# A change to a kernel

A Trainium2 kernel in Tile for eight cores. Each change is traced through the code before it is run; then its result is given, and at the end why.

## The inputs

From the reference program:

~~~python
D_MODEL = 2048
BATCH = 1
SEQ = 256
DEPTH = 2
N_MIXERS = 2
N_MLSTM = (DEPTH + 1) // 2
N_FOX = DEPTH // 2
MLSTM_HEADS = 4
MLSTM_DQK = D_MODEL // (2 * MLSTM_HEADS)
MLSTM_DV = D_MODEL // MLSTM_HEADS
MLSTM_QK = MLSTM_HEADS * MLSTM_DQK
MLSTM_V = MLSTM_HEADS * MLSTM_DV
MLSTM_IN = 2 * MLSTM_QK + 2 * MLSTM_V + 2 * MLSTM_HEADS
MLSTM_CHUNK = 64
GATE_SOFTCAP = 15.0
FOX_HEAD_DIM = 128
FOX_HEADS = D_MODEL // FOX_HEAD_DIM
FOX_IN = 3 * D_MODEL + FOX_HEADS
Q_BLOCK = 128
FFN_MULT = 256
D_FF = ((8 * D_MODEL + 3 * FFN_MULT - 1) // (3 * FFN_MULT)) * FFN_MULT
EPS = 1e-6
kernel_name = "hybrid_mlstm_fox_adaln_trunk"
_drawn_inputs = setup_float32
def setup_float32(seed: int = 0) -> dict:
    key = jax.random.key(0)
    ks = jax.random.split(key, 20)
    f32 = jnp.float32
    nrm = lambda k, shape, s: jax.random.normal(k, shape, f32) * s
    x = nrm(ks[0], (BATCH, SEQ, D_MODEL), 1.0)
    c = nrm(ks[1], (BATCH, D_MODEL), 1.0)
    ada_w = nrm(ks[2], (DEPTH, D_MODEL, 6 * D_MODEL), 0.5 * D_MODEL ** -0.5)
    ada_b = nrm(ks[3], (DEPTH, 6 * D_MODEL), 0.02)
    norm_mix_w = 1.0 + nrm(ks[4], (DEPTH, D_MODEL), 0.05)
    norm_ffn_w = 1.0 + nrm(ks[5], (DEPTH, D_MODEL), 0.05)
    mlstm_w_in = nrm(ks[6], (N_MLSTM, D_MODEL, MLSTM_IN), D_MODEL ** -0.5)
    b_i = nrm(ks[7], (N_MLSTM, MLSTM_HEADS), 0.1)
    b_f = jnp.linspace(3.0, 6.0, MLSTM_HEADS, dtype=f32)[None, :] + nrm(ks[8], (N_MLSTM, MLSTM_HEADS), 0.1)
    mlstm_b_gates = jnp.concatenate([b_i, b_f], axis=-1)
    mlstm_norm_w = 1.0 + nrm(ks[9], (N_MLSTM, MLSTM_V), 0.05)
    mlstm_w_out = nrm(ks[10], (N_MLSTM, MLSTM_V, D_MODEL), MLSTM_V ** -0.5)
    fox_w_in = nrm(ks[11], (N_FOX, D_MODEL, FOX_IN), D_MODEL ** -0.5)
    fox_b_f = 4.0 + nrm(ks[12], (N_FOX, FOX_HEADS), 0.5)
    fox_w_out = nrm(ks[13], (N_FOX, D_MODEL, D_MODEL), D_MODEL ** -0.5)
    ffn_w_gate_up = nrm(ks[14], (DEPTH, D_MODEL, 2 * D_FF), D_MODEL ** -0.5)
    ffn_w_down = nrm(ks[15], (DEPTH, D_FF, D_MODEL), D_FF ** -0.5)
    final_norm_w = 1.0 + nrm(ks[16], (D_MODEL,), 0.05)
    return {"x": x, "c": c, "ada_w": ada_w, "ada_b": ada_b,
            "norm_mix_w": norm_mix_w, "norm_ffn_w": norm_ffn_w,
            "mlstm_w_in": mlstm_w_in, "mlstm_b_gates": mlstm_b_gates,
            "mlstm_norm_w": mlstm_norm_w, "mlstm_w_out": mlstm_w_out,
            "fox_w_in": fox_w_in, "fox_b_f": fox_b_f, "fox_w_out": fox_w_out,
            "ffn_w_gate_up": ffn_w_gate_up, "ffn_w_down": ffn_w_down,
            "final_norm_w": final_norm_w}
def setup_float32(seed=0):
    import zlib
    import numpy as np
    out = dict(_drawn_inputs(seed))
    spreads = {}
    factors = {'norm_mix_w': 3.048, 'mlstm_norm_w': 6.476, 'fox_b_f': 82.288}
    for name, (base, spread) in spreads.items():
        noise = np.random.default_rng([zlib.crc32(name.encode()), seed]).standard_normal(out[name].shape)
        drawn = base * np.exp(spread * noise) if base else spread * noise
        out[name] = __import__('jax').numpy.asarray(drawn.astype(out[name].dtype))
    for name, factor in factors.items():
        out[name] = (out[name] * factor).astype(out[name].dtype)
    return out
def setup_inputs():
    return {k: jnp.asarray(v).astype(jnp.bfloat16) for k, v in setup_float32(0).items()}
~~~

## The kernel

This version passes the check below. Parts that the changes do not touch are left out, as marked.

~~~python
from concourse import mybir
import concourse.bass as bass
BF = mybir.dt.bfloat16
F32 = mybir.dt.float32
ACT = mybir.ActivationFunctionType
ALU = mybir.AluOpType
AX = mybir.AxisListType
ALLC = ("core_a", "core_b", "hbm")
GROUPS = [list(range(8))]
D = 2048
T = 128
EPS = 1e-6
WINDOW = 1.1e6
DMA_RATE = 310.0
SLACK = 150.0
CLOCKS = {}
LAG = 9000.0
LAG_END = 12000.0
W8 = 7
W6 = 4
W5 = 8
BIG = 1e30
def input_shard_spec():
    return {
        "norm_mix_w": (None, ALLC),
        "norm_ffn_w": (None, ALLC),
        "final_norm_w": (ALLC,),
        "mlstm_norm_w": (None, ALLC),
        "mlstm_w_out": (None, None, ALLC),
        "fox_w_out": (None, None, ALLC),
        "fox_b_f": (None, ALLC),
        "ffn_w_down": (None, ALLC, None),
    }
def kernel(tc, ins, outs):
    nc = tc.nc
    out = outs[0]
    pid = nc.sync.partition_id()
    head = pid // 2
    pid_s = nc.scalar.partition_id()
    pid_v = nc.vector.partition_id()
    from contextlib import ExitStack
    with ExitStack() as es:
        cp = es.enter_context(tc.sbuf_pool(name="const", bufs=1))
        w8 = es.enter_context(tc.sbuf_pool(name="w8", bufs=W8))
        w6 = es.enter_context(tc.sbuf_pool(name="w6", bufs=W6))
        w5 = es.enter_context(tc.sbuf_pool(name="w5", bufs=W5))
        gp = es.enter_context(tc.sbuf_pool(name="gat", bufs=5))
        wk = es.enter_context(tc.sbuf_pool(name="work", bufs=2))
        pp = es.enter_context(tc.psum_pool(name="pp", bufs=8))
        es.enter_context(tc.manual_schedule(engines={mybir.EngineType.PE, mybir.EngineType.DVE, mybir.EngineType.Activation, mybir.EngineType.Pool}))
        TE = nc.tensor
        U16 = mybir.dt.uint16
        clk = {"pe": 0.0, "dve": 0.0, "act": 0.0, "pool": 0.0}
        done = {}
        lastuse = {}
        banks = []
        def key(ap):
            return ap.tensor.name if hasattr(ap, "tensor") else ap.name
        def ready_at(keys, eng):
            t = 0.0
            for k in keys:
                if k in done:
                    e = done[k]
                    t = max(t, e[0] + (110.0 if e[1] == eng else 180.0))
            return t
        def note(eng, outs_, ins_, dur, chained=True):
            ko, ki = [key(o) for o in outs_], [key(i) for i in ins_]
            t = max(clk[eng], ready_at(ki, eng) if chained else 0.0, max([0.0] + [slot_free.get(k, 0.0) for k in ko]))
            clk[eng] = t + dur
            for k in ko:
                done[k] = (t + dur, eng)
            for k in ki + ko:
                lastuse[k] = max(lastuse.get(k, 0.0), t + dur)
        slot_free = {}
        class Eng:
            def __init__(self, e, nm):
                self.e, self.nm = e, nm
            def __getattr__(self, op):
                f = getattr(self.e, op)
                if op in ("dma_start", "preload_act_table_set"):
                    return f
                def call(*a_, **k_):
                    o = [k_["out"]] if "out" in k_ else [a_[0]]
                    if k_.get("accum_out") is not None:
# ... lines 85 to 105 left out
        V, S, P = Eng(nc.vector, "dve"), Eng(nc.scalar, "act"), Eng(nc.gpsimd, "pool")
        def mm(out_, lhsT, rhs, start, stop):
            n = 1
            for d in rhs.shape[1:]:
                n *= d
            note("pe", [out_], [lhsT, rhs], max(26.0, n * 0.516) * (4 if rhs.dtype == F32 else 1))
            TE.matmul(out_, lhsT=lhsT, rhs=rhs, start=start, stop=stop)
        def tr(out_, in_):
            note("pe", [out_], [in_], 66.0)
            TE.transpose(out_, in_, ident_b[:])
        def psum(shape, nm, dt=F32):
            t = pp.tile(shape, dt, name=nm, tag="ps")
            k = key(t[:])
            if len(banks) >= 8:
                slot_free[k] = lastuse.get(banks[-8], 0.0) + 150.0
            banks.append(k)
            return t
        def need(*tiles, w=(), c=()):
            return (tiles, w, c)
        hist = []
        def wdma(dst, src, nbytes):
            i = nc.sync.dma_start(out=dst, in_=src)
            tot = nbytes
            for prev, pb in reversed(hist):
                tot += pb
                if tot > WINDOW:
                    tc.add_manual_dep(
                        i.ins, prev.ins.name,
                        mybir.DependencyInfo(mybir.DependencyClass.Sync, mybir.DependencyReason.DATA),
                        reason="weight stream window")
                    break
            hist.append((i, nbytes))
# ... lines 138 to 140 left out
        def sent(dst, src):
            ks = key(src)
            t = max(clk["pool"], done[ks][0]) + 200.0
            clk["pool"] = t
            busy = 1300.0 if any(l_[4] is None or l_[4] > t for l_ in loads) else 0.0
            remote.append(t)
            remote.sort()
            done[key(dst)] = (t + 2500.0 + busy, "dma")
        BUFS = {"w8": W8, "w6": W6, "w5": W5}
        def reg(nm, tag, nbytes, uses):
            load_ix[nm] = len(loads)
            n = tag_n.get(tag, 0)
            tag_n[tag] = n + 1
            loads.append([nm, tag, nbytes / DMA_RATE, n, None])
            left[nm] = uses
        def rel(nm):
            left[nm] -= 1
            if left[nm] == 0:
                freed.setdefault(loads[load_ix[nm]][1], []).append(clk["pe"] + 1000.0)
# ... lines 160 to 178 left out
        def load256(view, nm, step=2):
            t = w8.tile([128, 16, 256], BF, name=nm, tag="w8")
            for q in range(0, 16, step):
                wdma(t[:, q:q + step, :], view[:, q:q + step, :], 128 * step * 512)
            reg(nm, "w8", 128 * 16 * 512, 1 if nm[:3] == "ada" else 2)
            return t, nm
        ada_v = ins["ada_w"].rearrange("l (k p) (q c n) -> l q p k c n", p=128, q=6, c=8)
        gu_v = ins["ffn_w_gate_up"].rearrange("l (k p) (s n) -> l s p k n", p=128, s=2)
        def ada_view(l, q):
            return ada_v[l, q][:, :, bass.ds(pid, 1), :].rearrange("p k c n -> p k (c n)")
        wts = {}
        def load_ada(l, q, step=2):
            wts[f"ada{l}{q}"] = load256(ada_view(l, q), f"ada{l}{q}", step)
        crow = cp.tile([16, 128], BF, name="crow")
        S.dma_start(out=crow[:], in_=ins["c"].rearrange("b (k p) -> (b k) p", p=128))
        S.preload_act_table_set("natural_log_exp_and_others")
        load_ada(0, 1, 8)
        rows = cp.tile([28, 128], BF, name="rows")
# ... lines 197 to 200 left out
        S.dma_start(out=rows[24:28, :], in_=ins["norm_mix_w"].rearrange("l (f p) -> (l f) p", p=128))
        load_ada(0, 0, 8)
        xf = w8.tile([128, 2, 2048], BF, name="xf", tag="w8")
        def load_x(h):
            wdma(xf[:, h, :], ins["x"][0, h * 128:(h + 1) * 128, :], 128 * 4096)
            reg(f"xf{h}", "w8" if h == 0 else "", 128 * 4096, 1)
        load_x(0)
        rows2 = cp.tile([8, 128], BF, name="rows2")
        x_in = cp.tile([128, 2, 256], BF, name="x_in")
        bg_bc = cp.tile([128, 8], BF, name="bg_bc")
        bf_bc = cp.tile([128, 2], BF, name="bf_bc")
        def small_loads():
            nc.sync.dma_start(out=bg_bc[:], in_=ins["mlstm_b_gates"][0:1, :].to_broadcast([128, 8]))
            nc.sync.dma_start(out=x_in[:], in_=ins["x"][0].rearrange("(h t) n -> t h n", t=128)[:, :, bass.ds(pid * 256, 256)])
            nc.sync.dma_start(out=rows2[0:4, :], in_=ins["norm_ffn_w"].rearrange("l (f p) -> (l f) p", p=128))
            nc.sync.dma_start(out=rows2[4:6, :], in_=ins["final_norm_w"].rearrange("(f p) -> f p", p=128))
            nc.sync.dma_start(out=rows2[6:8, :], in_=ins["mlstm_norm_w"].rearrange("l (f p) -> (l f) p", p=128))
            nc.sync.dma_start(out=bf_bc[:], in_=ins["fox_b_f"][0:1, :].to_broadcast([128, 2]))
        ident_f = cp.tile([128, 128], F32, name="ident_f")
        ident_b = cp.tile([128, 128], BF, name="ident_b")
        ones_f = cp.tile([128, 128], F32, name="ones_f")
        ones_b = cp.tile([128, 128], BF, name="ones_b")
        zeros_f = cp.tile([128, 128], F32, name="zeros_f")
        triu = cp.tile([128, 128], F32, name="triu")
        mask_st = cp.tile([128, 128], F32, name="mask_st")
        mask_qk = cp.tile([128, 128], F32, name="mask_qk")
        epsc = cp.tile([128, 1], F32, name="epsc")
        wd5 = [cp.tile([128, 2048], BF, name=f"wd5{l}") for l in range(2)]
        V.memset(ones_f[:], 1.0)
        V.memset(zeros_f[:], 0.0)
        P.affine_select(out=ident_f[:], in_=ones_f[:], pattern=[[1, 128]], compare_op=ALU.is_equal, fill=0.0, base=0, channel_multiplier=-1)
# ... lines 232 to 236 left out
        P.affine_select(out=triu[:], in_=ones_f[:], pattern=[[1, 128]], compare_op=ALU.is_ge, fill=0.0, base=0, channel_multiplier=-1)
        P.affine_select(out=mask_st[:], in_=zeros_f[:], pattern=[[1, 128]], compare_op=ALU.is_ge, fill=BIG, base=0, channel_multiplier=-1)
        P.affine_select(out=mask_qk[:], in_=zeros_f[:], pattern=[[-1, 128]], compare_op=ALU.is_ge, fill=BIG, base=0, channel_multiplier=1)
        wi = ins["mlstm_w_in"][0].rearrange("(k p) n -> p k n", p=128)
        wts["wq0"] = load256(wi[:, :, bass.ds(head * 256, 256)], "wq0")
        wg = cp.tile([128, 16, 8], BF, name="wg")
        small_loads()
        wdma(wg[:], wi[:, :, 6144:6152], 128 * 16 * 64)
        reg("wg0", "", 128 * 16 * 256, 2)
        wts["wg0"] = (wg, "wg0")
        wts["wk0"] = load256(wi[:, :, bass.ds(head * 256 + 1024, 256)], "wk0")
        load_x(1)
        wts["wv0"] = load256(wi[:, :, bass.ds(pid * 256 + 2048, 256)], "wv0")
        wts["wo0"] = load256(wi[:, :, bass.ds(pid * 256 + 4096, 256)], "wo0")
        load_ada(0, 2)
        wts["wout0"] = load256(ins["mlstm_w_out"][0].rearrange("(k p) n -> p k n", p=128), "wout0")
        load_ada(0, 4)
        load_ada(0, 3)
        def load_ffn(l):
            X = [w6.tile([128, 4, 768], BF, name=f"gx{l}{k4}", tag="w6") for k4 in range(4)]
            Y = [w5.tile([128, 4, 640], BF, name=f"gy{l}{k4}", tag="w5") for k4 in range(4)]
# ... lines 258 to 260 left out
                    def cols_(s_, c0, cn):
                        return gu_v[l, s_][:, k, bass.ds(pid * 704 + c0, cn)]
# ... lines 263 to 278 left out
            for q in range(4):
                t = w5.tile([128, 5, 512], BF, name=f"dn{l}{q}", tag="w5")
# ... lines 281 to 289 left out
        wfg = cp.tile([128, 16, 2], BF, name="wfg")
# ... lines 291 to 303 left out
        ccol = cp.tile([128, 16], F32, name="ccol")
        V.tensor_copy(ccol[:], pc_[:])
        ce = wk.tile([128, 16], F32, name="ce")
# ... lines 307 to 309 left out
        cs = cp.tile([128, 16], BF, name="cs")
# ... lines 311 to 313 left out
        cols = cp.tile([128, 36], F32, name="cols")
        V.tensor_copy(cols[:, 0:28], pt[:])
        def c_fin(f):
            return cols[:, 32 + f:33 + f]
        def c_mn(f):
            return cols[:, 34 + f:35 + f]
        mods = {}
        def ada(l, q):
# ... lines 322 to 327 left out
            m = cp.tile([128, 2], F32, name=f"mod{l}{q}")
            V.tensor_add(m[:], ps[:], cols[:, 6 * l + q:6 * l + q + 13:12])
            mods[l, q] = m
            if q in (1, 4):
                s_ = cp.tile([128, 2], F32, name=f"scl{l}{q}")
# ... lines 333 to 336 left out
        def first_residual():
            pt2 = psum([128, 8], "pt_rows2", BF)
            TE.transpose(pt2[:], rows2[:], ident_b[0:8, 0:8])
            V.tensor_copy(cols[:, 28:36], pt2[:])
            for h in range(2):
                px = psum([128, 2, 128], f"px{h}", BF)
                for f in range(2):
                    tr(px[:, f, :], x_in[:, h, f * 128:(f + 1) * 128])
                xt = wk.tile([128, 2, 128], F32, name=f"x{h}", tag=f"xs{h}")
                V.tensor_copy(xt[:], px[:])
                xs.append(xt)
        hilo = {}
        FB = 130
        UW = 264
        def gather(dst, src, h, raw=False):
            db, sb = (dst[:], src[:]) if raw else (dst[:].bitcast(U16), src[:].bitcast(U16))
            with tc.collective(replica_groups=GROUPS, shared_outs=[dst[:]], sems=1, stream=f"h{h}") as cc:
                (recv,) = cc.sems
                inc = cc.remote_dma_broadcast_einops(db, sb, remote_sem=recv, repeat="R p f -> S p R f")
                sent(dst[:], src[:])
                cc.wait_inc(recv, inc, acquire=[dst[:]])
        def rsqrt(dst, src, n, shape, nm):
            t = wk.tile(shape, F32, name=nm, tag=f"rsq{shape[1]}")
            S.activation(t[:], src, ACT.Ln, bias=epsc[:, 0:1], scale=1.0 / n)
            S.activation(dst, t[:], ACT.Exp, scale=-0.5)
        def r_col(ss, h, nm):
            r = wk.tile([128, 1], F32, name=f"r{nm}", tag=f"r{h}")
            rsqrt(r[:], ss[:], D, [128, 1], f"rc{nm}")
            return r
        def r_bc(ss, h, nm):
            ps = psum([128, 128], f"rps{nm}")
            mm(ps[:], ss[:, 0:1].to_broadcast([128, 128]), ident_f[:], True, True)
            rb = wk.tile([128, 128], F32, name=f"rb{nm}", tag=f"rb{h}")
            rsqrt(rb[:], ps[:], D, [128, 128], f"rbt{nm}")
            return rb
        def ss_of(G, nm):
            ss = wk.tile([128, 1], F32, name=f"ss{nm}", tag="ss", bufs=4)
            V.tensor_reduce(ss[:], G[:, :, 260:262].bitcast(F32).rearrange("p a b -> p (a b)"), axis=AX.X, op=ALU.add)
            return ss
        def square(h, xt, nm):
            sq = wk.tile([128, 2, 128], BF, name=f"sq{nm}", tag="T5", bufs=12)
            S.activation(sq[:], xt[:], ACT.Square)
            return sq
        def sumsq(sq, nm):
            ps = psum([128, 1], f"ssps{nm}")
            for f in range(2):
                mm(ps[:], sq[:, f, :], ones_b[:, 0:1], f == 0, f == 1)
            return ps
        def urhs(G):
            return lambda k, n: G[:, k // 2, (k % 2) * FB:(k % 2) * FB + n]
        def send_u(h, l, qs_, qh, nm):
# ... lines 388 to 390 left out
            U = wk.tile([128, UW], BF, name=f"U{nm}", tag="U")
# ... lines 392 to 400 left out
            G = gp.tile([128, 8, UW], BF, name=f"G{nm}", tag="G")
            gather(G, U, h)
            yield need(G)
            return G
        def proj(rhss, h, wfn, nm, ntile=2):
            n = 129 if h == 0 else 128
            if len(rhss) == 2:
                ps = [psum([128, 1, n], f"pp{nm}{j}") for j in range(2)]
                for i, rf in enumerate(rhss):
                    for j in range(2):
                        for k in range(16):
                            mm(ps[j][:, 0, :], wfn(j, k), rf(k, n), k == 0 and i == 0, k == 15 and i == 1)
                        yield need(*(hilo[h] if i == 0 and j == 1 else ()))
                return ps
            ps = psum([128, ntile, n], f"pp{nm}")
            for j in range(ntile):
                for k in range(16):
                    mm(ps[:, j, :], wfn(j, k), rhss[0](k, n), k == 0, k == 15)
                if j < ntile - 1:
                    yield need()
            return ps
        def evac(ps, h, rb, shw, nm, ntile=2):
            t = wk.tile([128, ntile, 128], F32, name=f"pt{nm}", tag="T1", bufs=9)
            parts = [(ps, slice(0, ntile))] if not isinstance(ps, list) else [(ps[j], slice(j, j + 1)) for j in range(2)]
            for p_, sl in parts:
                m_ = sl.stop - sl.start
                if h == 0:
                    S.copy(shw[:, sl].unsqueeze(2), p_[:, :, 128:129])
                V.tensor_mul(t[:, sl, :], p_[:, :, 0:128], rb[:].unsqueeze(1).to_broadcast([128, m_, 128]))
            return t
        def residual(h, ps, gmod, nm):
            xt = wk.tile([128, 2, 128], F32, name=f"x{nm}", tag=f"xs{h}")
            for f in range(2):
                V.scalar_tensor_tensor(xt[:, f, :], ps[:, f, :], gmod[:, f:f + 1], xs[h][:, f, :],
                                       op0=ALU.mult, op1=ALU.add)
            xs[h] = xt
        def out_proj(h, l, rt, rhs_fn):
            yield need(rt, w=[f"wout{l}"], c=[lambda: (l, 2) in mods])
            w = wts[f"wout{l}"][0]
            ps = psum([128, 2, 128], f"op{l}{h}")
            for f in range(2):
                for k in range(16):
                    mm(ps[:, f, :], w[:, k, f * 128:(f + 1) * 128], rhs_fn(k), k == 0, k == 15)
                if f == 0:
                    yield need()
            rel(f"wout{l}")
            residual(h, ps, mods[l, 2], f"o{l}{h}")
        def sigm(src, nbias, shape, ps_, nm):
            e = wk.tile(shape, F32, name=nm, tag="T5", bufs=12)
            S.activation(e[ps_], src, ACT.Exp, bias=nbias, scale=-1.0)
            S.activation(e[ps_], e[ps_], ACT.Ln, bias=1.0)
            S.activation(e[ps_], e[ps_], ACT.Exp, scale=-1.0)
            return e
        shws = {}
        def ffn(l, h):
            G = yield from send_u(h, l, 4, 3, f"f{l}{h}")
            rf = urhs(G)
            ss = ss_of(G, f"f{l}{h}")
            A = wk.tile([128, 6, 128], BF, name=f"A{l}{h}", tag=f"A{h}", bufs=1)
            P.memset(A[0:64, 5, :], 0.0)
            if h == 0:
                shws[l] = cp.tile([128, 6, 2], F32, name=f"shwf{l}", tag="shwf")
                shws[l, 'n'] = cp.tile([128, 6], F32, name=f"nshwf{l}", tag="nshwf")
# ... lines 464 to 466 left out
            X, Y = wts[f"gu{l}"]
            for n_, j in enumerate((0, 1, 5, 2, 3, 4)):
# ... lines 469 to 479 left out
                t = wk.tile([128, nt, 128], F32, name=f"t{l}{h}{j}", tag="T1", bufs=9)
# ... lines 481 to 501 left out
                def gated(j=j, t=t, e=e, gs=gs, us=us, nt=nt):
                    sg = wk.tile([128, 128], F32, name=f"sg{l}{h}{j}", tag="T5", bufs=12)
                    V.scalar_tensor_tensor(sg[us, :], t[gs, 0, :], shw[gs, j, 0:1], e[gs, :], op0=ALU.add, op1=ALU.mult)
                    V.scalar_tensor_tensor(A[us, j, :], t[us, nt - 1, :], shw[us, j, nt - 1:nt], sg[us, :], op0=ALU.add, op1=ALU.mult)
# ... lines 506 to 509 left out
            Dt = wk.tile([128, 16, 128], BF, name=f"D{l}{h}", tag="big4", bufs=2)
# ... lines 511 to 520 left out
            E = gp.tile([128, 8, 256], BF, name=f"E{l}{h}", tag="G")
# ... lines 522 to 533 left out
        xT = [wk.tile([128, 16, 128], BF, name=f"xT{h}", tag="big4", bufs=2) for h in range(2)]
        UHL = {}
        x_ss = []
        def x_rows(h):
            for k4 in range(4):
                px = psum([128, 4, 128], f"pxt{h}{k4}", BF)
                for i in range(4):
                    k = k4 * 4 + i
                    tr(px[:, i, :], xf[:, h, k * 128:(k + 1) * 128])
                (V.tensor_copy if k4 % 2 == 0 else S.copy)(xT[h][:, k4 * 4:k4 * 4 + 4, :], px[:])
        def x_sumsq(h):
            sqj = gp.tile([128, 2048], BF, name=f"sqj{h}", tag="G")
            ss = wk.tile([128, 1], F32, name=f"ssx{h}", tag="ss", bufs=4)
            S.activation(sqj[:], xf[:, h, :], ACT.Square, accum_out=ss[:])
            x_ss.append(ss)
        def start():
            GSs = []
            for i, q in enumerate((1, 0)):
                yield need(w=[f"ada0{q}"])
                ada(0, q)
                GSt = cp.tile([128, 8, 2], F32, name=f"GS{q}")
                gather(GSt, mods[0, q], i, raw=True)
                GSs.append(GSt)
            GS, GH = GSs
# ... lines 558 to 560 left out
            UH = [gp.tile([128, 16, 130], BF, name=f"UH{h}", tag="G") for h in range(2)]
            UL = [gp.tile([128, 16, 130], BF, name=f"UL{h}", tag="G") for h in range(2)]
            def sk(k):
                return GS[:, k // 2, k % 2:k % 2 + 1]
            def hi(h, k, eng):
                if eng is S:
                    S.activation(UH[h][:, k, 0:128], xT[h][:, k, :], ACT.Copy, scale=sk(k))
                else:
                    V.tensor_scalar_mul(UH[h][:, k, 0:128], xT[h][:, k, :], sk(k))
            def lo(h, k):
                V.scalar_tensor_tensor(UL[h][:, k, 0:128], xT[h][:, k, :], sk(k), UH[h][:, k, 0:128], op0=ALU.mult, op1=ALU.subtract)
            def lo_pool(h, k):
                xs_ = wk.tile([128, 2, 128], F32, name=f"xs{k}", tag="T1", bufs=9)
                P.tensor_mul(xs_[:], xT[h][:, k:k + 2, :], GS[:, k // 2, :].unsqueeze(2).to_broadcast([128, 2, 128]))
                P.tensor_sub(UL[h][:, k:k + 2, 0:128], xs_[:], UH[h][:, k:k + 2, 0:128])
            def col(t, h):
                return t[h][:, :, 128:129].rearrange("p (a b) c -> p a (b c)", b=2)
# ... lines 578 to 602 left out
        st = {}
        def bf_out(t, h, shw, nm, tag, lo=False):
            o = wk.tile([128, 2, 128], BF, name=f"o{nm}", tag=tag, bufs=1)
            for j in range(2):
                S.activation(o[:, j, :], t[:, j, :], ACT.Identity, bias=shw[:, j:j + 1])
            if not lo:
                return o
            l_ = wk.tile([128, 2, 128], BF, name=f"l{nm}", tag=tag + "l", bufs=1)
            for j in range(2):
                V.scalar_tensor_tensor(l_[:, j, :], t[:, j, :], shw[:, j:j + 1], o[:, j, :], op0=ALU.add, op1=ALU.subtract)
            return o, l_
        def to_rows(vT, nm):
            pv = psum([128, 2, 128], f"pv{nm}", BF)
            for j in range(2):
                tr(pv[:, j, :], vT[:, j, :])
            v = wk.tile([128, 256], BF, name=f"v{nm}", tag=f"v{nm[1]}", bufs=1)
            V.tensor_copy(v[:], pv[:].rearrange("p a b -> p (a b)"))
            return v
        def gates_mm(h, rf, wgt, ng, shgt, bias, rcol, nm):
            ps = psum([128, 2, ng], f"gps{nm}")
            for k in range(16):
                mm(ps[:, 0, :], rf(k, 128), wgt[:, k, :], k == 0, k == 15)
            if h == 0:
                for k in range(16):
                    mm(ps[:, 1, :], rf(k, 129)[:, 128:129].to_broadcast([128, 128]), wgt[:, k, :], k == 0, k == 15)
                V.tensor_add(shgt[:], ps[:, 1, :], bias)
            g = wk.tile([128, ng], F32, name=f"g{nm}", tag=f"g{ng}")
            V.scalar_tensor_tensor(g[:], ps[:, 0, :], rcol[:, 0:1], shgt[:], op0=ALU.mult, op1=ALU.add)
            return g
        shq0 = cp.tile([128, 4, 2], F32, name="shq0")
        nsho = cp.tile([128, 2], F32, name="nsho")
        shg0 = cp.tile([128, 8], F32, name="shg0")
        def wl(w):
            return lambda j, k: w[:, k, j * 128:(j + 1) * 128]
        def mlstm(h):
            yield need(c=[lambda: h in UHL and (h == 0 or (0, "v") in st)])
            uh, ul, uht, ult = UHL[h]
            hilo[h] = (ult,)
            yield need(uht, w=["wq0"])
            ps = yield from proj([uh, ul], h, wl(wts["wq0"][0]), f"q0{h}")
            rel("wq0")
            yield need(x_ss[h])
            rb, rcol = r_bc(x_ss[h], h, f"x{h}"), r_col(x_ss[h], h, f"x{h}")
            q = bf_out(evac(ps, h, rb, shq0[:, 0, :], f"q0{h}"), h, shq0[:, 0, :], f"q0{h}", f"q{h}", lo=True)
            yield need(w=["wg0"])
            g8 = gates_mm(h, uh, wts["wg0"][0], 8, shg0, bg_bc[:], rcol, f"g0{h}")
            g2c = wk.tile([128, 2], F32, name=f"g2c{h}", tag="g2c")
            V.tensor_copy(g2c[:], g8[:, bass.ds(pid_v // 2, 2, 4)])
            e1 = wk.tile([128, 2], F32, name=f"ge{h}", tag="ge")
            S.activation(e1[:], g2c[:], ACT.Exp, scale=-2.0 / 15.0)
            V.tensor_scalar_add(e1[:], e1[:], 1.0)
            e2 = wk.tile([128, 2], F32, name=f"ge2{h}", tag="ge2")
            V.reciprocal(e2[:], e1[:])
            lg = wk.tile([128, 2], F32, name=f"lg{h}", tag=f"lg{h}", bufs=1)
            V.tensor_scalar(lg[:], e2[:], 30.0, -15.0, op0=ALU.mult, op1=ALU.add)
            e3 = wk.tile([128, 1], F32, name=f"ge3{h}", tag="ge3")
            S.activation(e3[:], lg[:, 1:2], ACT.Exp, scale=-1.0)
            nlf = wk.tile([128, 1], F32, name=f"nlf{h}", tag=f"nlf{h}", bufs=1)
            S.activation(nlf[:], e3[:], ACT.Ln, bias=1.0)
            st[h, "nlf"] = nlf
            yield need(w=["wk0"])
            ps = yield from proj([uh, ul], h, wl(wts["wk0"][0]), f"k0{h}")
            rel("wk0")
            st[h, "k"] = bf_out(evac(ps, h, rb, shq0[:, 1, :], f"k0{h}"), h, shq0[:, 1, :], f"k0{h}", f"k{h}", lo=True)
            yield need(nlf)
            pc = psum([128, 2, 128], f"pc{h}")
            bc = lambda t: t[:, 0:1].to_broadcast([128, 128])
            mm(pc[:, 0, :], bc(lg), ident_f[:], True, False)
            if h == 1:
                mm(pc[:, 0, :], bc(st[0, "nlf"]), ones_f[:], False, False)
            mm(pc[:, 0, :], bc(nlf), triu[:], False, True)
            if h == 1:
                mm(pc[:, 1, :], bc(st[0, "nlf"]), ones_f[:], True, False)
            mm(pc[:, 1, :], bc(nlf), triu[:], h == 0, True)
            M = wk.tile([128, 128], F32, name=f"M{h}", tag=f"M{h}", bufs=1)
            V.tensor_tensor_scan(M[:], zeros_f[:], pc[:, 0, :], 0.0 if h == 0 else st[0, "M"][:, 127:128],
                                 op0=ALU.max, op1=ALU.max)
            st[h, "M"] = M
            pa = psum([128, 1], f"pa{h}")
            if h == 1:
                mm(pa[:], ones_f[:], st[0, "nlf"][:, 0:1], True, False)
            mm(pa[:], triu[:], nlf[:, 0:1], h == 0, True)
            ac = wk.tile([128, 1], F32, name=f"ac{h}", tag=f"ac{h}", bufs=1)
            V.tensor_add(ac[:], lg[:, 0:1], pa[:])
            st[h, "a"] = ac
            Mm = wk.tile([128, 128], F32, name=f"Mm{h}", tag="T5", bufs=12)
            V.tensor_add(Mm[:], M[:], mask_st[:])
            nb = wk.tile([128, 128], F32, name=f"nb{h}", tag="T5", bufs=12)
            V.tensor_sub(nb[:], pc[:, 1, :], M[:])
            emm = wk.tile([128, 128], F32, name=f"emm{h}", tag="T5", bufs=12)
            S.activation(emm[:], nb[:], ACT.Exp)
            yield need(*q, *st[h, "k"])
            Ps = []
            for s in range(h + 1):
                ps = psum([128, 128], f"sc{h}{s}")
                for j in range(2):
                    for i, (a_, b_) in enumerate(((0, 0), (0, 1), (1, 0))):
                        mm(ps[:], st[s, "k"][a_][:, j, :], q[b_][:, j, :], j == 0 and i == 0, j == 1 and i == 2)
                E1 = wk.tile([128, 128], F32, name=f"E{h}{s}", tag="T5", bufs=12)
                S.activation(E1[:], (Mm if s == h else M)[:], ACT.Exp, bias=st[s, "a"][:, 0:1], scale=-1.0)
                Pm = wk.tile([128, 128], BF, name=f"P{h}{s}", tag="T5", bufs=12)
                V.scalar_tensor_tensor(Pm[:], ps[:], 1.0 / 16.0, E1[:], op0=ALU.mult, op1=ALU.mult)
                Ps.append(Pm)
            yield need(w=["wv0"])
            ps = yield from proj([uh], h, wl(wts["wv0"][0]), f"v0{h}")
            rel("wv0")
            vT = bf_out(evac(ps, h, rb, shq0[:, 2, :], f"v0{h}"), h, shq0[:, 2, :], f"v0{h}", "vT")
            yield need(w=["wo0"])
            pso = yield from proj([uh], h, wl(wts["wo0"][0]), f"o0{h}")
            rel("wo0")
            to = evac(pso, h, rb, shq0[:, 3, :], f"o0{h}")
            if h == 0:
                V.tensor_scalar_mul(nsho[:], shq0[:, 3, :], -1.0)
            oe = wk.tile([128, 2, 128], F32, name=f"oe{h}", tag="T1", bufs=9)
            for j in range(2):
                S.activation(oe[:, j, :], to[:, j, :], ACT.Exp, bias=nsho[:, j:j + 1], scale=-1.0)
            og = wk.tile([128, 2, 128], F32, name=f"og{h}", tag="T1", bufs=9)
            S.activation(og[:], oe[:], ACT.Ln, bias=1.0)
            S.activation(og[:], og[:], ACT.Exp, scale=-1.0)
            yield need(vT)
            st[h, "v"] = to_rows(vT, f"0{h}")
            yield need(*Ps)
            pn = psum([128, 3, 128], f"pn{h}")
            for s in range(h + 1):
                mm(pn[:, 2, :], ones_b[:], Ps[s][:], s == 0, s == h)
            for j in range(2):
                for s in range(h + 1):
                    mm(pn[:, j, :], st[s, "v"][:, j * 128:(j + 1) * 128], Ps[s][:], s == 0, s == h)
            af = wk.tile([128, 128], F32, name=f"af{h}", tag="T5", bufs=12)
            S.activation(af[:], pn[:, 2, :], ACT.Abs)
            V.tensor_max(af[:], af[:], emm[:])
            ar = wk.tile([128, 128], F32, name=f"ar{h}", tag="T5", bufs=12)
            S.activation(ar[:], af[:], ACT.Ln)
            S.activation(ar[:], ar[:], ACT.Exp, scale=-1.0)
            hs = wk.tile([128, 2, 128], F32, name=f"hs{h}", tag="T1", bufs=9)
            V.tensor_mul(hs[:], pn[:, 0:2, :], ar[:].unsqueeze(1).to_broadcast([128, 2, 128]))
            sq = square(h, hs, f"y{h}")
            Y = wk.tile([128, 260], BF, name=f"Y{h}", tag="Y")
            for j in range(2):
                V.scalar_tensor_tensor(Y[:, j * 128:(j + 1) * 128], hs[:, j, :], c_mn(j), og[:, j, :], op0=ALU.mult, op1=ALU.mult)
            V.memset(Y[:, 258:260], 0.0)
            yield need(sq)
            sps = sumsq(sq, f"y{h}")
            V.tensor_copy(Y[:, 256:258].bitcast(F32), sps[:])
            GY = gp.tile([128, 8, 260], BF, name=f"GY{h}", tag="G")
            gather(GY, Y, h)
            yield need(GY)
            s4 = wk.tile([128, 4], F32, name=f"s4{h}", tag="s4")
            V.tensor_reduce(s4[:], GY[:, :, 256:258].bitcast(F32).rearrange("p (a b) c -> p a (b c)", b=2), axis=AX.X, op=ALU.add)
            r4 = wk.tile([128, 4], BF, name=f"r4{h}", tag="r4")
            rsqrt(r4[:], s4[:], 512, [128, 4], f"r4t{h}")
            yield need(GY, w=["wout0"])
            w = wts["wout0"][0]
            rb4 = wk.tile([128, 4, 128], F32, name=f"rb4{h}", tag="big4", bufs=2)
            pf = []
            for f in range(2):
                ps = psum([128, 4, 128], f"op0{h}{f}")
                for j in range(4):
                    for i in range(4):
                        k = 4 * j + i
                        mm(ps[:, j, :], w[:, k, f * 128:(f + 1) * 128], GY[:, k // 2, (k % 2) * 128:(k % 2) * 128 + 128], i == 0, i == 3)
                if f == 0:
                    yield need(r4)
                    pr = psum([128, 4, 128], f"pr{h}")
                    for j in range(4):
                        mm(pr[:, j, :], r4[:, j:j + 1].to_broadcast([128, 128]), ident_b[:], True, True)
                    S.copy(rb4[:], pr[:])
                t4 = wk.tile([128, 4, 128], F32, name=f"t4{h}{f}", tag="big4", bufs=2)
                V.tensor_mul(t4[:], ps[:], rb4[:])
                so = wk.tile([128, 128], F32, name=f"so{h}{f}", tag="T5", bufs=12)
                V.tensor_reduce(so[:], t4[:].rearrange("p j t -> p t j"), axis=AX.X, op=ALU.add)
                pf.append(so)
            rel("wout0")
            yield need(c=[lambda: (0, 2) in mods])
            xt = wk.tile([128, 2, 128], F32, name=f"xo0{h}", tag=f"xs{h}")
            for f in range(2):
                V.scalar_tensor_tensor(xt[:, f, :], pf[f][:], mods[0, 2][:, f:f + 1], xs[h][:, f, :], op0=ALU.mult, op1=ALU.add)
            xs[h] = xt
        shq1 = cp.tile([128, 3, 2], F32, name="shq1")
        shf = cp.tile([128, 2], F32, name="shf")
        def fox(h):
            yield need(c=[lambda: h == 0 or (0, "v1") in st])
            G = yield from send_u(h, 1, 1, 0, f"m1{h}")
            rf = urhs(G)
# ... lines 787 to 790 left out
            ab_ = wk.tile([128, 2], F32, name=f"fab{h}", tag="fab")
            S.activation(ab_[:], g2c[:], ACT.Abs)
            fe = wk.tile([128, 2], F32, name=f"fe{h}", tag="fe")
            S.activation(fe[:], ab_[:], ACT.Exp, scale=-1.0)
            fl = wk.tile([128, 2], F32, name=f"fl{h}", tag="fl")
            S.activation(fl[:], fe[:], ACT.Ln, bias=1.0)
            mn = wk.tile([128, 2], F32, name=f"fmn{h}", tag="fmn")
            V.tensor_scalar_min(mn[:], g2c[:], 0.0)
            nl = wk.tile([128, 2], F32, name=f"nl{h}", tag=f"nl{h}", bufs=1)
            V.tensor_sub(nl[:], fl[:], mn[:])
            st[h, "nl"] = nl
            yield need(w=["wq1"])
            ps = yield from proj([rf], h, wl(wts["wq1"][0]), f"q1{h}")
            rel("wq1")
            rb = r_bc(ss, h, f"m1{h}")
            q = bf_out(evac(ps, h, rb, shq1[:, 0, :], f"q1{h}"), h, shq1[:, 0, :], f"q1{h}", f"q{h}")
            yield need(w=["wk1"])
            ps = yield from proj([rf], h, wl(wts["wk1"][0]), f"k1{h}")
            rel("wk1")
            st[h, "k1"] = bf_out(evac(ps, h, rb, shq1[:, 1, :], f"k1{h}"), h, shq1[:, 1, :], f"k1{h}", f"k{h}")
            yield need(nl)
            pc = psum([128, 2, 128], f"fpc{h}")
            for j in range(2):
                if h == 1:
                    mm(pc[:, j, :], st[0, "nl"][:, j:j + 1].to_broadcast([128, 128]), ones_f[:], True, False)
                mm(pc[:, j, :], nl[:, j:j + 1].to_broadcast([128, 128]), triu[:], h == 0, True)
            cm = wk.tile([128, 2, 128 * (h + 1)], F32, name=f"cm{h}", tag=f"cm{h}", bufs=1)
            V.tensor_sub(cm[:, :, 128 * h:128 * h + 128], pc[:], mask_qk[:].unsqueeze(1).to_broadcast([128, 2, 128]))
            if h == 0:
                cm0 = wk.tile([128, 2, 128], F32, name="cm0", tag="cm0k", bufs=1)
                S.copy(cm0[:], pc[:])
                st["cm0"] = cm0
            else:
                S.copy(cm[:, :, 0:128], st["cm0"][:])
            yield need(q, st[h, "k1"])
            nk = 128 * (h + 1)
            O = wk.tile([128, 2, 128], BF, name=f"O{h}", tag="T5", bufs=12)
            Pns = []
            for j in range(2):
# ... lines 830 to 832 left out
                t = wk.tile([128, nk], F32, name=f"ft{h}{j}", tag="T1", bufs=9)
                V.scalar_tensor_tensor(t[:], ps[:], 128.0 ** -0.5, cm[:, j, :], op0=ALU.mult, op1=ALU.add)
                nm_ = wk.tile([128, 1], F32, name=f"fnm{h}{j}", tag="fnm")
                V.tensor_reduce(nm_[:], t[:], axis=AX.X, op=ALU.max, negate=True)
                Pe = wk.tile([128, nk], F32, name=f"fp{h}{j}", tag="T1", bufs=9)
                sm = wk.tile([128, 1], F32, name=f"fsm{h}{j}", tag="fsm")
                S.activation(Pe[:], t[:], ACT.Exp, bias=nm_[:, 0:1], accum_out=sm[:])
                ri = wk.tile([128, 1], F32, name=f"fri{h}{j}", tag="fri")
                V.reciprocal(ri[:], sm[:])
                Pn = wk.tile([128, nk], BF, name=f"fpn{h}{j}", tag="T5", bufs=12)
# ... lines 843 to 851 left out
            for j in range(2):
# ... lines 853 to 856 left out
                PT = wk.tile([128, h + 1, 128], BF, name=f"fPT{h}{j}", tag="T5", bufs=12)
# ... lines 858 to 865 left out
            GO = gp.tile([128, 8, 256], BF, name=f"GO{h}", tag="G")
# ... lines 867 to 872 left out
        def final(h):
            xt = xs[h]
            sq = square(h, xt, f"fin{h}")
            z = wk.tile([128, 2, 128], BF, name=f"z{h}", tag="T5", bufs=12)
# ... lines 877 to 883 left out
            F = wk.tile([128, 260], BF, name=f"F{h}", tag="Y")
# ... lines 885 to 887 left out
            GF = gp.tile([128, 8, 260], BF, name=f"GF{h}", tag="G")
            gather(GF, F, h)
            yield need(GF)
            ss = wk.tile([128, 1], F32, name=f"ssfin{h}", tag="ss", bufs=4)
            V.tensor_reduce(ss[:], GF[:, :, 256:258].bitcast(F32).rearrange("p a b -> p (a b)"), axis=AX.X, op=ALU.add)
            r = r_col(ss, h, f"fin{h}")
            ob = wk.tile([128, 8, 256], BF, name=f"ob{h}", tag="big4", bufs=2)
# ... lines 895 to 899 left out
        def half(h):
            yield from mlstm(h)
            yield from ffn(0, h)
            yield from fox(h)
            if h == 0:
                lag[0] = LAG_END
            yield from ffn(1, h)
            yield from final(h)
        def gemvs():
            for l, q in ((0, 2), (0, 4), (0, 3), (0, 5), (1, 1), (1, 0), (1, 2), (1, 4), (1, 3), (1, 5)):
                yield need(w=[f"ada{l}{q}"])
                ada(l, q)
        tasks = [start(), gemvs(), half(0), half(1)]
        wants = [need() for _ in tasks]
        live = list(range(len(tasks)))
        work = [0.0] * len(tasks)
        lag = [LAG]
        def when(r):
            tiles, ws, cs_ = r
            if not all(c() for c in cs_):
                return None
            t = ready_at([key(x[:]) for x in tiles], "pe")
            for w in ws:
                a_ = arrival(w)
                if a_ is None:
                    return None
                t = max(t, a_)
            return t
        while live or CLOCKS.update(clk):
            ts = [(when(wants[i]), n, i) for n, i in enumerate(live)]
            ts = [t for t in ts if t[0] is not None]
            now = [t for t in ts if t[0] <= clk["pe"] + SLACK]
            order = [0, 2, 3, 1] if work[2] - work[3] < lag[0] else [0, 3, 2, 1]
            i = min(now, key=lambda t: order.index(t[2]))[2] if now else min(ts)[2]
            t = when(wants[i])
            clk["pe"] = max(clk["pe"], t)
            w0 = clk["pe"]
            try:
                wants[i] = next(tasks[i])
            except StopIteration:
                live.remove(i)
            work[i] += clk["pe"] - w0
~~~

## The check

Each version is built for the chip and then run in the instruction-level simulator with its race detector on. The run must end, and the outputs must be finite and agree with the reference within bounds. A version can fail by a data race, a semaphore race, a deadlock, NaN or inf, wrong values, a read of memory that it has not written, or a refusal by the build. The simulator fills memory that was never written with NaN and refuses most reads of bytes that still belong to an earlier tile. Tile gives a tile its slot at its first write; tiles of one tag take their slots in the order in which the code first writes them, while other ready work may be reordered; a deadlock over slots is found when the kernel is built.

## Change 1, to the kernel above

~~~diff
--- before.py
+++ after.py
@@ -13,10 +13,9 @@
 WINDOW = 1.1e6
 DMA_RATE = 310.0
 SLACK = 150.0
-CLOCKS = {}
-LAG = 9000.0
-LAG_END = 12000.0
-W8 = 7
+LAG = 15000.0
+LAG_END = 6000.0
+W8 = 6
 W6 = 4
 W5 = 8
 BIG = 1e30
@@ -35,7 +34,6 @@
     nc = tc.nc
     out = outs[0]
     pid = nc.sync.partition_id()
-    head = pid // 2
     pid_s = nc.scalar.partition_id()
     pid_v = nc.vector.partition_id()
     from contextlib import ExitStack
@@ -44,7 +42,7 @@
         w8 = es.enter_context(tc.sbuf_pool(name="w8", bufs=W8))
         w6 = es.enter_context(tc.sbuf_pool(name="w6", bufs=W6))
         w5 = es.enter_context(tc.sbuf_pool(name="w5", bufs=W5))
-        gp = es.enter_context(tc.sbuf_pool(name="gat", bufs=5))
+        gp = es.enter_context(tc.sbuf_pool(name="gat", bufs=6))
         wk = es.enter_context(tc.sbuf_pool(name="work", bufs=2))
         pp = es.enter_context(tc.psum_pool(name="pp", bufs=8))
         es.enter_context(tc.manual_schedule(engines={mybir.EngineType.PE, mybir.EngineType.DVE, mybir.EngineType.Activation, mybir.EngineType.Pool}))
@@ -238,13 +236,17 @@
         P.affine_select(out=mask_st[:], in_=zeros_f[:], pattern=[[1, 128]], compare_op=ALU.is_ge, fill=BIG, base=0, channel_multiplier=-1)
         P.affine_select(out=mask_qk[:], in_=zeros_f[:], pattern=[[-1, 128]], compare_op=ALU.is_ge, fill=BIG, base=0, channel_multiplier=1)
         wi = ins["mlstm_w_in"][0].rearrange("(k p) n -> p k n", p=128)
-        wts["wq0"] = load256(wi[:, :, bass.ds(head * 256, 256)], "wq0")
+        wqk = w8.tile([128, 16, 2, 128], BF, name="wqk0", tag="w8")
+        for q in range(0, 16, 4):
+            for j in range(2):
+                wdma(wqk[:, q:q + 4, j, :], wi[:, q:q + 4, bass.ds(pid * 128 + 1024 * j, 128)], 128 * 4 * 512)
+        reg("wqk0", "w8", 128 * 16 * 512, 2)
+        wts["wqk0"] = (wqk, "wqk0")
         wg = cp.tile([128, 16, 8], BF, name="wg")
         small_loads()
         wdma(wg[:], wi[:, :, 6144:6152], 128 * 16 * 64)
         reg("wg0", "", 128 * 16 * 256, 2)
         wts["wg0"] = (wg, "wg0")
-        wts["wk0"] = load256(wi[:, :, bass.ds(head * 256 + 1024, 256)], "wk0")
         load_x(1)
         wts["wv0"] = load256(wi[:, :, bass.ds(pid * 256 + 2048, 256)], "wv0")
         wts["wo0"] = load256(wi[:, :, bass.ds(pid * 256 + 4096, 256)], "wo0")
@@ -638,12 +640,12 @@
             yield need(c=[lambda: h in UHL and (h == 0 or (0, "v") in st)])
             uh, ul, uht, ult = UHL[h]
             hilo[h] = (ult,)
-            yield need(uht, w=["wq0"])
-            ps = yield from proj([uh, ul], h, wl(wts["wq0"][0]), f"q0{h}")
-            rel("wq0")
+            yield need(uht, w=["wqk0"])
+            ps = yield from proj([uh, ul], h, lambda j, k: wqk[:, k, j, :], f"q0{h}")
+            rel("wqk0")
             yield need(x_ss[h])
             rb, rcol = r_bc(x_ss[h], h, f"x{h}"), r_col(x_ss[h], h, f"x{h}")
-            q = bf_out(evac(ps, h, rb, shq0[:, 0, :], f"q0{h}"), h, shq0[:, 0, :], f"q0{h}", f"q{h}", lo=True)
+            st[h, "qk"] = bf_out(evac(ps, h, rb, shq0[:, 0, :], f"q0{h}"), h, shq0[:, 0, :], f"q0{h}", f"qk{h}", lo=True)
             yield need(w=["wg0"])
             g8 = gates_mm(h, uh, wts["wg0"][0], 8, shg0, bg_bc[:], rcol, f"g0{h}")
             g2c = wk.tile([128, 2], F32, name=f"g2c{h}", tag="g2c")
@@ -660,10 +662,17 @@
             nlf = wk.tile([128, 1], F32, name=f"nlf{h}", tag=f"nlf{h}", bufs=1)
             S.activation(nlf[:], e3[:], ACT.Ln, bias=1.0)
             st[h, "nlf"] = nlf
-            yield need(w=["wk0"])
-            ps = yield from proj([uh, ul], h, wl(wts["wk0"][0]), f"k0{h}")
-            rel("wk0")
-            st[h, "k"] = bf_out(evac(ps, h, rb, shq0[:, 1, :], f"k0{h}"), h, shq0[:, 1, :], f"k0{h}", f"k{h}", lo=True)
+            yield need(*st[h, "qk"])
+            SC = []
+            for s in range(h + 1):
+                ps = psum([128, 128], f"sc{h}{s}")
+                for i, (a_, b_) in enumerate(((0, 0), (0, 1), (1, 0))):
+                    mm(ps[:], st[s, "qk"][a_][:, 1, :], st[h, "qk"][b_][:, 0, :], i == 0, i == 2)
+                sp = wk.tile([128, 128], F32, name=f"sp{h}{s}", tag="T5", bufs=12)
+                S.copy(sp[:], ps[:])
+                sg = gp.tile([128, 8, 128], F32, name=f"SG{h}{s}", tag="G")
+                gather(sg, sp, h, raw=True)
+                SC.append(sg)
             yield need(nlf)
             pc = psum([128, 2, 128], f"pc{h}")
             bc = lambda t: t[:, 0:1].to_broadcast([128, 128])
@@ -691,18 +700,11 @@
             V.tensor_sub(nb[:], pc[:, 1, :], M[:])
             emm = wk.tile([128, 128], F32, name=f"emm{h}", tag="T5", bufs=12)
             S.activation(emm[:], nb[:], ACT.Exp)
-            yield need(*q, *st[h, "k"])
-            Ps = []
+            E1s = []
             for s in range(h + 1):
-                ps = psum([128, 128], f"sc{h}{s}")
-                for j in range(2):
-                    for i, (a_, b_) in enumerate(((0, 0), (0, 1), (1, 0))):
-                        mm(ps[:], st[s, "k"][a_][:, j, :], q[b_][:, j, :], j == 0 and i == 0, j == 1 and i == 2)
                 E1 = wk.tile([128, 128], F32, name=f"E{h}{s}", tag="T5", bufs=12)
                 S.activation(E1[:], (Mm if s == h else M)[:], ACT.Exp, bias=st[s, "a"][:, 0:1], scale=-1.0)
-                Pm = wk.tile([128, 128], BF, name=f"P{h}{s}", tag="T5", bufs=12)
-                V.scalar_tensor_tensor(Pm[:], ps[:], 1.0 / 16.0, E1[:], op0=ALU.mult, op1=ALU.mult)
-                Ps.append(Pm)
+                E1s.append(E1)
             yield need(w=["wv0"])
             ps = yield from proj([uh], h, wl(wts["wv0"][0]), f"v0{h}")
             rel("wv0")
@@ -721,6 +723,15 @@
             S.activation(og[:], og[:], ACT.Exp, scale=-1.0)
             yield need(vT)
             st[h, "v"] = to_rows(vT, f"0{h}")
+            yield need(*SC)
+            Ps = []
+            for s in range(h + 1):
+                sm_ = wk.tile([128, 128], F32, name=f"sm{h}{s}", tag="T5", bufs=12)
+                V.tensor_add(sm_[:], SC[s][:, bass.ds(pid_v // 2 * 2, 1), :].rearrange("p a t -> p (a t)"),
+                             SC[s][:, bass.ds(pid_v // 2 * 2 + 1, 1), :].rearrange("p a t -> p (a t)"))
+                Pm = wk.tile([128, 128], BF, name=f"P{h}{s}", tag="T5", bufs=12)
+                V.scalar_tensor_tensor(Pm[:], sm_[:], 1.0 / 16.0, E1s[s][:], op0=ALU.mult, op1=ALU.mult)
+                Ps.append(Pm)
             yield need(*Ps)
             pn = psum([128, 3, 128], f"pn{h}")
             for s in range(h + 1):
@@ -753,7 +764,7 @@
             rsqrt(r4[:], s4[:], 512, [128, 4], f"r4t{h}")
             yield need(GY, w=["wout0"])
             w = wts["wout0"][0]
-            rb4 = wk.tile([128, 4, 128], F32, name=f"rb4{h}", tag="big4", bufs=2)
+            rb4 = wk.tile([128, 4, 128], F32, name=f"rb4{h}", tag="q2", bufs=2)
             pf = []
             for f in range(2):
                 ps = psum([128, 4, 128], f"op0{h}{f}")
@@ -767,7 +778,7 @@
                     for j in range(4):
                         mm(pr[:, j, :], r4[:, j:j + 1].to_broadcast([128, 128]), ident_b[:], True, True)
                     S.copy(rb4[:], pr[:])
-                t4 = wk.tile([128, 4, 128], F32, name=f"t4{h}{f}", tag="big4", bufs=2)
+                t4 = wk.tile([128, 4, 128], F32, name=f"t4{h}{f}", tag="q2", bufs=2)
                 V.tensor_mul(t4[:], ps[:], rb4[:])
                 so = wk.tile([128, 128], F32, name=f"so{h}{f}", tag="T5", bufs=12)
                 V.tensor_reduce(so[:], t4[:].rearrange("p j t -> p t j"), axis=AX.X, op=ALU.add)
@@ -803,11 +814,11 @@
             ps = yield from proj([rf], h, wl(wts["wq1"][0]), f"q1{h}")
             rel("wq1")
             rb = r_bc(ss, h, f"m1{h}")
-            q = bf_out(evac(ps, h, rb, shq1[:, 0, :], f"q1{h}"), h, shq1[:, 0, :], f"q1{h}", f"q{h}")
+            q = bf_out(evac(ps, h, rb, shq1[:, 0, :], f"q1{h}"), h, shq1[:, 0, :], f"q1{h}", f"qk{h}")
             yield need(w=["wk1"])
             ps = yield from proj([rf], h, wl(wts["wk1"][0]), f"k1{h}")
             rel("wk1")
-            st[h, "k1"] = bf_out(evac(ps, h, rb, shq1[:, 1, :], f"k1{h}"), h, shq1[:, 1, :], f"k1{h}", f"k{h}")
+            st[h, "k1"] = bf_out(evac(ps, h, rb, shq1[:, 1, :], f"k1{h}"), h, shq1[:, 1, :], f"k1{h}", f"qk{h}l")
             yield need(nl)
             pc = psum([128, 2, 128], f"fpc{h}")
             for j in range(2):
@@ -925,7 +936,7 @@
                     return None
                 t = max(t, a_)
             return t
-        while live or CLOCKS.update(clk):
+        while live:
             ts = [(when(wants[i]), n, i) for n, i in enumerate(live)]
             ts = [t for t in ts if t[0] is not None]
             now = [t for t in ts if t[0] <= clk["pe"] + SLACK]
~~~

### Trace

1. Hunks in order.
- Constants: `CLOCKS` goes, `LAG` 9000 to 15000, `LAG_END` 12000 to 6000, `W8` 7 to 6.
- `head` goes.
- Pool `gat`, tag `G`: `bufs` 5 to 6.
- Loads: `wq0` and `wk0` (two `w8` tiles) become one tile `wqk0` [128,16,2,128].
- `mlstm` projection: one `proj` gives q in j=0 and k in j=1; tags `qk{h}` and `qk{h}l`.
- Scores: partial scores over 128 dims, copied to `sp` (tag `T5`), gathered into `SG{h}{s}` (tag `G`).
- `E1` is kept in `E1s`; after `vT` the pair of partial scores is added and multiplied by `E1`.
- `rb4`, `t4`: tag `big4` becomes `q2`.
- `fox`: q uses `qk{h}`, k1 uses `qk{h}l`.
- The final loop no longer updates `CLOCKS`.

2. Names. Is a removed name still used? The printed uses of `head` are in the `wq0` and `wk0` loads, both removed. `CLOCKS` was used only in the `while`. `wts["wq0"]`, `wts["wk0"]` and `st[h, "k"]` have no printed use left; fox uses `st[h, "k1"]`. Parts of `start` and `fox` are left out and are not guessed at. `proj` reads `wqk` through the closure; `need(..., w=["wqk0"])` finds `reg("wqk0", ...)`.

3. The load. q runs 0, 4, 8, 12 and j 0, 1: eight DMAs, each [128,4,128]. For pid 5, j=0 takes columns 640..767 and j=1 takes 1664..1791. The projection has 2*1024 columns of q and k, so both are in bounds (pid 7 ends at 2047). All 16 k and both j are written, so `wqk[:, k, j, :]` never reads an unwritten byte. Uses are 2, and `rel("wqk0")` runs once per half.

4. Arithmetic. Head dimension is 256; head 2 covers columns 512..767, held by cores 4 and 5. Core 5 computes dims 640..767 of q and k. The old sum ran over j = 0, 1; the new one splits that sum over two cores. In `mm(ps[:], st[s, "qk"][a_][:, 1, :], st[h, "qk"][b_][:, 0, :], ...)` the k half is stationary and q is moving, giving [key, query], as before. The three products hi*hi, hi*lo and lo*hi remain, and start/stop are i==0 and i==2. For h=1, s=0 the k comes from half 0. The biases `shq0[:, 0, 0:1]` and `[:, 0, 1:2]` now serve q and k, written by `evac` at h=0 from column 128 of each j. `shq0[:, 1, :]` is simply not used.

5. Gather and selection. `gather(sg, sp, h, raw=True)` has F32 on both sides, [128,128] into [128,8,128], the same raw form that `GSt` uses. Rank order is confirmed by `GS[:, k // 2, ...]`. For pid 5, `pid_v // 2 * 2` is 4, so slices 4 and 5 are read; pid 7 reads 6 and 7, in bounds. Both `tensor_add` inputs are F32 SBUF tiles over all 128 partitions from partition 0, in the same quadrant, so the hang that the Trainium skill describes for VectorE inputs in different quadrants is not met. A register-held offset on VectorE is already used for `g8`. The `1/16` scale is applied after the sum. Values agree with the old form up to fp32 rounding.

6. Tag `G`, six slots. The first tiles are `sqj0`, `sqj1`, `UH0`, `UH1`, `UL0`, `UL1`: six at most. The `sqj` tiles have no reader, so their slots return after the Square. `UL0` returns after the combined projection, since `[uh, ul]` is its only printed proj use. In mlstm(0), `SG00` takes one slot and is last read by the add before `GY0`. For h=1, `UH1`, `SG10` and `SG11` can be held together while half 0 holds `GY0` or an FFN tile or two: about five. mlstm(1) cannot begin before `(0, "v") in st`, by which time `uh` of half 0 has its last proj issued. Does any SG release depend on a later G allocation? Between SG's gather and the add stand only the gates, `wv0`, `wo0` and `to_rows`, none of which takes a G slot. No cycle appears within a half. Across halves the other half's small count fits.

7. Single-buffered `qk0`. fox(0) rewrites it; mlstm(1) reads `st[0, "qk"]`. Could fox(0)'s write be issued first? The old `k0` tag carried the same sharing. With LAG 15000, half 0 is preferred until `work[2] - work[3]` reaches 15 µs. A 64-matmul projection is about 64*66 = 4.2 µs. mlstm(0) is roughly 4.2 + 2.1 + 2.1 + 2.1 plus small ones, about 12 µs; FFN gate/up adds 11*16*66 ns = 11.6 µs before the down part. So half 1 is preferred well before fox(0), and its reads of `st[0, "qk"]` follow its first projection, about 5 µs in. Half 0's gather waits also let half 1 run. The margin is wide, though it rests on the model clock.

8. Tag `w8`, six slots. First writes: `ada01`, `ada00`, `xf`, `wqk0`, `wv0`, `wo0` fill six. Then `ada02` and `wout0` follow the two `start` GEMVs, `ada04` follows `xf`, and `ada03` needs `ada02` or `wqk0`. `wqk0` is released after mlstm(1)'s first projection, which needs only `(0, "v")`, hence `wv0` and `wo0`, already resident. One fewer slot is matched by one fewer tile; no circular wait.

9. Space per partition. `w8`: minus 8192. `G`: the slot is 8*264*2 = 4224, so plus 4224. `q2`: 2 * 2048 = plus 4096. q, k and their lo tags: eight of 512 become four, minus 2048. Net minus 1920 bytes. `big4` keeps its 4096 slots because of `xT`.

10. `T5` and `q2`. Live in mlstm(1): `sp10`, `sp11`, `emm`, two `E1`, briefly `Mm` and `nb`, later `sm` and `P`; half 0 adds a few. Twelve hold this, and `sp` returns once sent. `q2` with two slots holds `rb4` and one `t4`; the second `t4` waits only for the first's reduction, issued before it.

11. Semaphores. For h=1, `SG10` and `SG11` are sent back to back on stream `h1`, without the first being consumed. Could an increment of the second meet the first's wait? Each `gather` opens its own `tc.collective(..., sems=1, stream=...)`, with its own `recv` and its own `wait_inc(..., acquire=[dst[:]])`. Nothing printed puts both on one semaphore, but whether the builder reuses one within a stream is not shown, and the Trainium skill does not say. This stays the open risk. All cores issue the gathers in the same order.

12. PSUM. `sc{h}{s}` is [128,128] F32, 512 bytes in one bank, read by `S.copy` instead of VectorE and released at once. The eight-bank tag is unchanged. `pn` still has every `Ps` ready through `need(*Ps)`.

13. Weighing. No certain fault was found in shapes, slots, space or values. The riskiest new access is the paired gather `SG10`/`SG11` on one stream, with a per-gather `cc.sems` and the acquire on `dst` as the closing line; second is `qk0` reuse by fox(0), closed by the lag test. The forecast is a pass, with a semaphore race or a slot deadlock as the leading alternatives.

Verdict before the run: it passes the check (chance of passing: 71 in 100).

### Result

The version passed the check.

## Why change 1 passed

A near version deadlocked:

~~~text
concourse.bass_interp.DeadlockException: Deadlock detected!
Tile t410_1954 (needed by I-1955, InstTensorTensor from kernel.py::103) is waiting for a slot of tag 'big4' of pool 'work' (bufs=2); all of that tag's slots are held by D00_1895, rb41_1842.
Tile ada13_369 (needed by I-370, InstDMACopy from kernel.py::126) is waiting for a slot of tag 'w8' of pool 'w8' (bufs=7); all of that tag's slots are held by ada10_304, ada12_342, ada14_360, wk1_324, wout1_351, wq1_315, wv1_333.
If the tiles on a line above must be live at the same time, raise bufs= for their tag or give some of them another tag.
[cut]
~~~

From that version to this one (the hunks that bear on the fault; 10 others are left out):

~~~diff
--- before.py
+++ after.py
@@ -753,5 +765,5 @@
             yield need(GY, w=["wout0"])
             w = wts["wout0"][0]
-            rb4 = wk.tile([128, 4, 128], F32, name=f"rb4{h}", tag="big4", bufs=2)
+            rb4 = wk.tile([128, 4, 128], F32, name=f"rb4{h}", tag="q2", bufs=2)
             pf = []
             for f in range(2):
@@ -767,5 +779,5 @@
                         mm(pr[:, j, :], r4[:, j:j + 1].to_broadcast([128, 128]), ident_b[:], True, True)
                     S.copy(rb4[:], pr[:])
-                t4 = wk.tile([128, 4, 128], F32, name=f"t4{h}{f}", tag="big4", bufs=2)
+                t4 = wk.tile([128, 4, 128], F32, name=f"t4{h}{f}", tag="q2", bufs=2)
                 V.tensor_mul(t4[:], ps[:], rb4[:])
                 so = wk.tile([128, 128], F32, name=f"so{h}{f}", tag="T5", bufs=12)
~~~

The easiest place to break was slot tag `big4`, `bufs=2`, shared in the old kernel by `xT`, `Dt` of `ffn`, `rb4`, `t4` and `ob` of `final`. What rules out the reported wait in this version is `tag="q2"` on `rb4` and `t4`; this version with `big4` there was not run.

The near version still had `tag="big4"` there. Its message says `t410_1954` waits while `D00_1895` and `rb41_1842` hold both slots. `rb41` cannot be released before `V.tensor_mul(t4[:], ps[:], rb4[:])`, which needs `t410`. So everything hung on `D00`, whose readers are left out; likely its release lies behind the stalled tensor instruction. The `w8` line, `ada13_369`, is likely a consequence of the same stall.

With `q2`, only `rb4` and the two `t4` of each half share two slots. Between `S.copy(rb4[:], pr[:])` and the last `V.tensor_reduce` there is no `yield`, so the other half cannot interpose a first write. The second `t4` needs only the first one's `V.tensor_reduce`, already issued.

The kernel before the change had the same `big4` tags. What protected it was likely its traced order, with `LAG = 9000.0`, in which no `Dt` held a slot at that point. The rule comes from the message and the code.

On a chip. No chip run of this version is shown, and a pass in the simulator leaves that open.

The trace in hindsight. The forecast was right. Step 10 decided it: `q2` holds `rb4` and one `t4`. It closes the slot cycle without naming `Dt` as the sharer of `big4`.

Step 6, "Between SG's gather and the add stand only the gates": false for h=1, where the `SG11` allocation and gather follow `SG10`'s. Step 8, "needs only `(0, "v")`": the code also asks `h in UHL` and then `uht`.

Step 9 recounts to -8192 + 4224 + 4096 - 2048 = -1920.

Step 7 rests on the model clock and unseen `ffn` lines; step 6's "about five" is an estimate resting on left-out lines. For the simulator, the pass settles steps 7 and 11: `qk0` reuse and back-to-back gathers.

To carry over. When traced order between two interleaved halves changes, list every tile sharing a small slot tag and check whether one half can hold a slot between the other half's mutually dependent first writes.
